# Transformer layer with convolution, retention, dilated attention and feed-forward branches

A Trainium2 kernel in Tile, and a series of changes to it. Each change is traced through the code, then its result is given.

The kernel projects 16 token tiles with split float32r matmuls, feeds a gated convolution and a retention recurrence, and stores attention queries, keys and values in DRAM tiles. `attention(p)` then serves three head pairs: `build(p, c)` fills 512-column quarters of `qs`, `khi` and `klo`, and `branch4`, `branch1` and `branch16` read them at dilations 4, 1 and 16. A list `todo` of countdown entries, advanced by `tick` after each of the 24 `attend` calls of a pass, interleaves builds, the three stages of `combine` and, in the last pass, early loads for the output projection. The output projection and a squared-ReLU feed-forward finish two column halves, with weights passing through shared pool slots. The framework orders accesses to a tile as the code writes them, so the order in which `tick` runs entries decides which values a reader sees.

## The inputs

The reference program's inputs, by name, type and shape:

~~~text
x: float32 [1, 2048, 1024]
norm1_g: float32 [1, 1024]
w_in: float32 [1, 1024, 2816]
conv_w: float32 [1, 31, 256]
conv_b: float32 [1, 256]
conv_g: float32 [1, 256]
ret_g: float32 [1, 384]
q_g: float32 [1, 64]
k_g: float32 [1, 64]
w_out: float32 [1, 1024, 1024]
norm2_g: float32 [1, 1024]
w_ff1: float32 [1, 1024, 4096]
w_ff2: float32 [1, 4096, 1024]
rel_bias: float32 [32, 6]
~~~

## The kernel

This version passes the check below.

~~~python
import math
from contextlib import ExitStack
import numpy as np
import concourse.bass as bass
from concourse import mybir
from concourse._compat import with_exitstack
F32 = mybir.dt.float32
F32R = mybir.dt.float32r
I32 = mybir.dt.int32
AF = mybir.ActivationFunctionType
ALU = mybir.AluOpType
AX = mybir.AxisListType
PSUM = bass.MemoryType.PSUM
DRAM = bass.MemoryType.DRAM
P = 128
D = 1024
KT = D // P
S = 2048
NT = S // P
FF = 4096
NF = FF // P
CONV = 256
TAPS = 31
HEADS = 6
W3 = 384
EPS = 1e-6
DILS = (1, 4, 16)
BIG = 1e30
TW = 384
HALF = 1024
GRP = 2
LEAD = 2
GAP = 2
WB = 8
LATER = 1000
CONV_A = (1, 0, 1, 0, 1)
CH = 512
@with_exitstack
def kernel_body(ctx, tc, x, xT, w_in, g1, g2, conv_w, conv_b, conv_g, ret_g, qk_g,
                             w_out, w_ff1, w_ff2, rel_bias, ident_c, bands_c, rope_c, decay_c,
                             causal_c, groups_c, outT):
    nc = tc.nc
    const = ctx.enter_context(tc.tile_pool(name="const", bufs=1))
    small = ctx.enter_context(tc.tile_pool(name="small", bufs=4))
    dram = ctx.enter_context(tc.tile_pool(name="dram", bufs=1, space=DRAM))
    qkT_d = [[dram.tile([P, 2, CH], F32, name=f"qkT_d{p}_{c}") for c in range(4)] for p in range(3)]
    v_d = dram.tile([S, W3], F32, name="v_d")
    o_d = [[dram.tile([S, 132], F32, name=f"o_d{b}_{p}") for p in range(3)] for b in range(3)]
    mix_d = [[dram.tile([P, HALF], F32, name=f"mix_d{k}_{h}") for h in range(2)] for k in range(KT)]
    band_d = dram.tile([HEADS * 3, P * TW], F32, name="band_d")
    def load_const(src, shape, name):
        t = const.tile(shape, F32, name=name)
        nc.sync.dma_start(out=t[:], in_=src)
        return t
    ident = load_const(ident_c, [P, P], "ident")
    ones = const.tile([P, 1], F32, name="ones")
    nc.vector.memset(ones[:], 1.0)
    g1t = load_const(g1, [P, KT], "g1t")
    g2t = load_const(g2, [P, KT], "g2t")
    rstd = const.tile([P, NT], F32, name="rstd")
    rhalf = const.tile([P, NT], F32, name="rhalf")
    power = const.tile([P, 1], F32, name="power")
    nc.vector.memset(power[:], -0.5)
    def rsqrt(y, x, n):
        nc.gpsimd.tensor_tensor(out=y, in0=x, in1=power[:].to_broadcast([P, n]), op=ALU.pow)
    def bc(ap, shape, axis):
        return ap.unsqueeze(axis).to_broadcast(shape)
    psA = ctx.enter_context(tc.tile_pool(name="psA", bufs=2, space=PSUM))
    consA = ctx.enter_context(tc.tile_pool(name="consA", bufs=1))
    stage = ctx.enter_context(tc.tile_pool(name="stage", bufs=3))
    proj = ExitStack()
    cv1 = proj.enter_context(tc.tile_pool(name="cv1", bufs=1))
    wp = proj.enter_context(tc.tile_pool(name="wp", bufs=48))
    hp = proj.enter_context(tc.tile_pool(name="hp", bufs=6))
    xp = proj.enter_context(tc.tile_pool(name="xp", bufs=2))
    first = ExitStack()
    rp = first.enter_context(tc.tile_pool(name="rp", bufs=2))
    glu = ExitStack()
    cvw = glu.enter_context(tc.tile_pool(name="cvw", bufs=16, side="right"))
    cvp = glu.enter_context(tc.tile_pool(name="cvp", bufs=2, side="right"))
    def load_a(src, shape, name, pool=consA):
        t = pool.tile(shape, F32, name=name)
        nc.sync.dma_start(out=t[:], in_=src)
        return t
    def split_weights(c0, n, pool, tag):
        hi, lo = [], []
        for k0 in range(0, KT, 2):
            raw = stage.tile([P, 2, 512], F32, tag="raw", name=f"wraw{c0}_{k0}")
            nc.sync.dma_start(out=raw[:, :, :n],
                              in_=w_in[k0 * P:(k0 + 2) * P, c0:c0 + n].rearrange("(u p) c -> p u c", p=P))
            for u in range(2):
                k = k0 + u
                a = pool.tile([P, n], F32R, tag=tag, name=f"whi{c0}_{k}")
                b = pool.tile([P, n], F32R, tag=tag, name=f"wlo{c0}_{k}")
                nc.scalar.activation(out=a[:], in_=raw[:, u, :n], func=AF.Copy, scale=g1t[:, k:k + 1])
                nc.vector.scalar_tensor_tensor(out=b[:], in0=raw[:, u, :n], scalar=g1t[:, k:k + 1],
                                               in1=a[:].bitcast(F32), op0=ALU.mult, op1=ALU.subtract)
                hi.append(a)
                lo.append(b)
        return hi, lo
    xsrc = xT.rearrange("(k p) t -> p k t", p=P)
    def load_x(i):
        xs = xp.tile([P, KT, P], F32, tag="xs", name="xs")
        nc.sync.dma_start(out=xs[:], in_=xsrc[:, :, P * i:P * (i + 1)])
        return xs
    def load_xn(i):
        xn = cvp.tile([P, D], F32, tag="xn", name="xn", bufs=1)
        nc.sync.dma_start(out=xn[:], in_=x[i * P:(i + 1) * P, :])
        return xn
    def split_x(xs):
        hh = hp.tile([P, KT, P], F32R, tag="h", name="hh")
        hl = hp.tile([P, KT, P], F32R, tag="h", name="hl")
        nc.scalar.activation(out=hh[:], in_=xs[:], func=AF.Copy)
        nc.vector.tensor_tensor(out=hl[:], in0=xs[:], in1=hh[:].bitcast(F32), op=ALU.subtract)
        return hh, hl
    def gemm(ps, hs, ws):
        hh, hl = hs
        wh, wl = ws
        for k in range(KT):
            for m, (a, b) in enumerate(((hh, wh), (hh, wl), (hl, wh))):
                nc.tensor.matmul(ps, a[:, k, :], b[k][:], start=(k == 0 and m == 0), stop=(k == KT - 1 and m == 2))
    def bias_bands():
        rb = cv1.tile([33, HEADS], F32, name="rb")
        nc.vector.memset(rb[:], 1.0)
        nc.sync.dma_start(out=rb[0:32, :], in_=rel_bias)
        for b in range(3):
            bands = rp.tile([33, TW], F32, tag="rqk", name="bands")
            nc.sync.dma_start(out=bands[:], in_=bands_c[:, b, :])
            for h in range(HEADS):
                pb = psA.tile([P, 512], F32, tag="pt", name="pb")
                nc.tensor.matmul(pb[:, :TW], rb[:, h:h + 1].to_broadcast([33, P]), bands[:],
                                 start=True, stop=True)
                bt = rp.tile([P, TW], F32, tag="rtmp", name="bt")
                nc.scalar.activation(out=bt[:], in_=pb[:, :TW], func=AF.Copy)
                nc.sync.dma_start(out=band_d[h * 3 + b].rearrange("(q w) -> q w", w=TW), in_=bt[:])
    x_first = [load_x(0)]
    w_conv = split_weights(0, 2 * CONV, cvw, "cw")
    xn_first = [load_xn(0)]
    x_first.append(load_x(1))
    xn_first.append(load_xn(1))
    w_ret = [split_weights(512 + g * W3, W3, wp, "w") for g in range(3)]
    bias_bands()
    cwt = load_a(conv_w, [P, 2, TAPS], "cwt", cv1)
    cbt = load_a(conv_b, [P, 2], "cbt", cv1)
    cgh = load_a(conv_g, [P, 2], "cgh", cv1)
    nc.vector.tensor_scalar(out=cgh[:], in0=cgh[:], scalar1=0.5, scalar2=None, op0=ALU.mult)
    grp = load_a(groups_c[:, 0:2], [P, 2], "grp", cv1)
    cbufs = []
    gq = load_a(qk_g[0], [P, 64], "gq")
    gk = load_a(qk_g[1], [P, 64], "gk")
    nc.vector.scalar_tensor_tensor(out=gq[:], in0=gq[:], scalar=-0.125, in1=gk[:],
                                   op0=ALU.mult, op1=ALU.mult)
    decay = load_a(decay_c, [P, 4, HEADS], "decay")
    causal = load_a(causal_c, [P, P], "causal")
    blocks4 = load_a(groups_c[:, 2:6], [P, 4], "blocks4")
    retg = load_a(ret_g, [P, W3], "retg")
    st8 = consA.tile([P, 2, 64], F32, name="st8")
    nc.vector.memset(st8[:], 0.0)
    def conv_chunk(c):
        cbuf = cbufs[c]
        accs = [cv1.tile([P, CH], F32, tag=f"acc{j}", name=f"acc{j}")[:] for j in range(2)]
        for w in range(TAPS):
            for j in range(2):
                src = cbuf[:, j, w:w + CH]
                if w == 0:
                    nc.vector.tensor_scalar(out=accs[j], in0=src, scalar1=cwt[:, j, 0:1],
                                            scalar2=cbt[:, j:j + 1], op0=ALU.mult, op1=ALU.add)
                else:
                    nc.vector.scalar_tensor_tensor(out=accs[j], in0=src, scalar=cwt[:, j, w:w + 1],
                                                   in1=accs[j], op0=ALU.mult, op1=ALU.add)
            if w % 3 == 2:
                yield
        for _ in range(2):
            yield
        pm = psA.tile([P, 512], F32, tag="o", name="pm")
        for j in range(2):
            sq = cv1.tile([P, CH], F32, tag="tc", name="sqc")[:]
            nc.scalar.activation(out=sq, in_=accs[j], func=AF.Square)
            for q in range(4):
                nc.tensor.matmul(pm[:, (j * 4 + q) * 2:(j * 4 + q) * 2 + 2], sq[:, q * P:(q + 1) * P],
                                 grp[:], start=True, stop=True)
        ms = small.tile([P, 16], F32, tag="msc", name="msc", bufs=2)
        nc.vector.tensor_scalar(out=ms[:], in0=pm[:, 0:16], scalar1=EPS, scalar2=None, op0=ALU.add)
        rc = small.tile([P, 16], F32, tag="rc", name="rc", bufs=2)
        rsqrt(rc[:], ms[:], 16)
        for _ in range(2):
            yield
        for j in range(2):
            pr = psA.tile([P, 512], F32, tag="pt", name="pr")
            for q in range(4):
                for g in range(2):
                    cc = (j * 4 + q) * 2 + g
                    nc.tensor.matmul(pr[g * 64:(g + 1) * 64, q * P:(q + 1) * P],
                                     rc[:, cc:cc + 1].to_broadcast([P, 64]), ident[:],
                                     start=True, stop=True)
            hn = accs[j]
            nc.vector.scalar_tensor_tensor(out=hn, in0=accs[j], scalar=cgh[:, j:j + 1], in1=pr[:],
                                           op0=ALU.mult, op1=ALU.mult)
            th = cv1.tile([P, CH], F32, tag="tc", name="thc")[:]
            nc.scalar.activation(out=th, in_=hn, func=AF.Tanh)
            nc.vector.scalar_tensor_tensor(out=th, in0=th, scalar=1.0, in1=hn,
                                           op0=ALU.add, op1=ALU.mult)
            nc.sync.dma_start(out=mix_d[j][c // 2][:, (c % 2) * CH:(c % 2 + 1) * CH], in_=th)
        yield
    def conv_part(i):
        xs = x_first[i] if i < 2 else load_x(i)
        hs = split_x(xs)
        xn = xn_first[i] if i < 2 else load_xn(i)
        ms = small.tile([P, 1], F32, tag="ms1", name="ms")
        nc.scalar.activation(out=xn[:], in_=xn[:], func=AF.Square, accum_out=ms[:])
        nc.vector.tensor_scalar(out=ms[:], in0=ms[:], scalar1=1.0 / D, scalar2=EPS, op0=ALU.mult, op1=ALU.add)
        rsqrt(rstd[:, i:i + 1], ms[:], 1)
        nc.vector.tensor_scalar(out=rhalf[:, i:i + 1], in0=rstd[:, i:i + 1], scalar1=0.5, scalar2=None,
                                op0=ALU.mult)
        ps = psA.tile([P, 512], F32, tag="mm", name="ps")
        gemm(ps[:], hs, w_conv)
        aa = cvp.tile([P, CONV], F32, tag="aa", name="aa")
        nc.scalar.activation(out=aa[:], in_=ps[:, 0:CONV], func=AF.Copy, scale=rhalf[:, i:i + 1])
        th = cvp.tile([P, CONV], F32, tag="th", name="th")
        nc.scalar.activation(out=th[:], in_=ps[:, CONV:2 * CONV], func=AF.Tanh, scale=rhalf[:, i:i + 1])
        nc.vector.scalar_tensor_tensor(out=aa[:], in0=th[:], scalar=1.0, in1=aa[:],
                                       op0=ALU.add, op1=ALU.mult)
        pt = psA.tile([P, 512], F32, tag="pt", name="ptc")
        for j in range(2):
            nc.tensor.transpose(pt[:, j * P:(j + 1) * P], aa[:, j * P:(j + 1) * P], ident[:])
        if i % 4 == 0:
            cbuf = cv1.tile([P, 2, TAPS - 1 + CH], F32, tag="cbuf", name="cbuf", bufs=2)
            if i == 0:
                nc.vector.memset(cbuf[:, :, 0:TAPS - 1], 0.0)
            else:
                nc.gpsimd.tensor_copy(out=cbuf[:, :, 0:TAPS - 1], in_=cbufs[-1][:, :, CH:CH + TAPS - 1])
            cbufs.append(cbuf)
        t0 = TAPS - 1 + (i % 4) * P
        nc.scalar.activation(out=cbufs[-1][:, :, t0:t0 + P],
                             in_=pt[:, 0:2 * P].rearrange("p (j t) -> p j t", j=2), func=AF.Copy)
        return hs
    def retain(i, hs):
        rs = rstd[:, i:i + 1]
        rt = rp.tile([P, 2, 2, 32], F32, tag="rt", name="rt")
        nc.sync.dma_start(out=rt[:], in_=rope_c[i * P:(i + 1) * P])
        ps = psA.tile([P, 512], F32, tag="mm", name="ps")
        gemm(ps[:, :W3], hs, w_ret[0])
        raw = rp.tile([P, W3], F32, tag="raw", name="rraw", bufs=1)
        nc.scalar.activation(out=raw[:], in_=ps[:, :W3], func=AF.Copy, scale=rs)
        qk = rp.tile([P, W3], F32, tag="rqk", name="rqk")
        tmp = rp.tile([P, W3], F32, tag="rtmp", name="rtmp")
        r4 = raw[:].rearrange("p (s h d) -> p s h d", s=2, h=HEADS)
        q4 = qk[:].rearrange("p (s h d) -> p s h d", s=2, h=HEADS)
        t4 = tmp[:].rearrange("p (s h d) -> p s h d", s=2, h=HEADS)
        nc.vector.tensor_tensor(out=q4, in0=r4, in1=bc(rt[:, 0], [P, 2, HEADS, 32], 2), op=ALU.mult)
        for s in range(2):
            for e in range(2):
                nc.vector.tensor_tensor(out=t4[:, s, :, e::2], in0=r4[:, s, :, 1 - e::2],
                                        in1=bc(rt[:, 1, s, e::2], [P, HEADS, 16], 1), op=ALU.mult)
        nc.vector.tensor_tensor(out=qk[:], in0=qk[:], in1=tmp[:], op=ALU.add)
        yield
        ps = psA.tile([P, 512], F32, tag="mm", name="ps")
        gemm(ps[:, :W3], hs, w_ret[1])
        vv = rp.tile([P, W3], F32, tag="rv", name="rv")
        v3 = vv[:].rearrange("p (h d) -> p h d", h=HEADS)
        nc.scalar.activation(out=vv[:], in_=ps[:, :W3], func=AF.Copy, scale=rs)
        nc.vector.tensor_tensor(out=v3, in0=v3, in1=bc(decay[:, 0], [P, HEADS, 64], 2), op=ALU.mult)
        yield
        ps = psA.tile([P, 512], F32, tag="mm", name="ps")
        gemm(ps[:, :W3], hs, w_ret[2])
        sg = rp.tile([P, W3], F32, tag="rg", name="rg")
        th = rp.tile([P, W3], F32, tag="rtmp", name="rth")
        nc.scalar.activation(out=sg[:], in_=ps[:, :W3], func=AF.Copy, scale=rhalf[:, i:i + 1])
        nc.scalar.activation(out=th[:], in_=ps[:, :W3], func=AF.Tanh, scale=rhalf[:, i:i + 1])
        nc.vector.scalar_tensor_tensor(out=sg[:], in0=th[:], scalar=1.0, in1=sg[:], op0=ALU.add, op1=ALU.mult)
        nc.gpsimd.tensor_tensor(out=sg[:], in0=sg[:], in1=retg[:], op=ALU.mult)
        yield
        pt = psA.tile([P, 512], F32, tag="pt", name="ptr")
        for s in range(2):
            nc.tensor.transpose(pt[:, s * P:(s + 1) * P], qk[:, s * 192:s * 192 + P], ident[:])
            nc.tensor.transpose(pt[0:64, (2 + s) * P:(3 + s) * P], qk[:, s * 192 + P:s * 192 + 192], ident[:])
        kT = rp.tile([P, 2, P], F32, tag="rkT", name="rkT", bufs=1)
        nc.scalar.activation(out=kT[:, 0, :], in_=pt[:, P:2 * P], func=AF.Copy)
        nc.scalar.activation(out=kT[0:64, 1, :], in_=pt[0:64, 3 * P:4 * P], func=AF.Copy)
        qm = rp.tile([P, HEADS, P], F32, tag="rqm", name="rqm", bufs=1)
        for h in range(HEADS):
            n, c = (P, 0) if h < 4 else (64, 2 * P)
            nc.scalar.activation(out=qm[0:n, h, :], in_=pt[0:n, c:c + P], func=AF.Copy,
                                 scale=blocks4[0:n, h % 4:h % 4 + 1])
        sm = rp.tile([P, HEADS, P], F32, tag="rsm", name="rsm", bufs=1)
        for a, (h0, h1, n) in enumerate(((0, 4, P), (4, 6, 64))):
            sp = psA.tile([P, 512], F32, tag="s", name="rsp")
            w = (h1 - h0) * P
            nc.tensor.matmul(sp[:, :w], kT[0:n, a, :], qm[0:n, h0:h1, :], start=True, stop=True)
            nc.vector.tensor_tensor(out=sm[:, h0:h1, :], in0=sp[:, :w].rearrange("p (a t) -> p a t", t=P),
                                    in1=bc(causal[:], [P, h1 - h0, P], 1), op=ALU.mult)
        if i > 0:
            qT = rp.tile([P, 2, P], F32, tag="rqT", name="rqT", bufs=1)
            nc.scalar.activation(out=qT[:, 0, :], in_=pt[:, 0:P], func=AF.Copy)
            nc.scalar.activation(out=qT[0:64, 1, :], in_=pt[0:64, 2 * P:3 * P], func=AF.Copy)
            sd = rp.tile([P, HEADS, 64], F32, tag="rtmp", name="rsd")
            nc.vector.tensor_tensor(out=sd[:, 0:4, :], in0=bc(st8[:, 0, :], [P, 4, 64], 1),
                                    in1=bc(blocks4[:], [P, 4, 64], 2), op=ALU.mult)
            nc.vector.tensor_tensor(out=sd[0:64, 4:6, :], in0=bc(st8[0:64, 1, :], [64, 2, 64], 1),
                                    in1=bc(blocks4[0:64, 0:2], [64, 2, 64], 2), op=ALU.mult)
        yield
        po = psA.tile([P, 512], F32, tag="o", name="rpo")
        if i > 0:
            nc.tensor.matmul(po[:, 0:256], qT[:, 0, :], sd[:, 0:4, :], start=True, stop=False)
            nc.tensor.matmul(po[:, 256:W3], qT[0:64, 1, :], sd[0:64, 4:6, :], start=False, stop=False)
        for h in range(HEADS):
            nc.tensor.matmul(po[:, h * 64:(h + 1) * 64], sm[:, h, :], vv[:, h * 64:(h + 1) * 64],
                             start=(i == 0), stop=(i == 0 or h == HEADS - 1))
        if i < NT - 1:
            pk = psA.tile([P, 512], F32, tag="o", name="rpk")
            for h in range(HEADS):
                r = slice(32 * (h % 4), 32 * (h % 4) + 32)
                a = h // 4
                nc.tensor.matmul(pk[r, a * 64:(a + 1) * 64], qk[:, 192 + 32 * h:192 + 32 * h + 32],
                                 vv[:, h * 64:(h + 1) * 64], start=True, stop=True)
            for a in range(2):
                n = P if a == 0 else 64
                nc.vector.tensor_tensor(out=st8[0:n, a, :], in0=st8[0:n, a, :], in1=pk[0:n, a * 64:(a + 1) * 64],
                                        op=ALU.add)
                nc.vector.tensor_scalar(out=st8[0:n, a, :], in0=st8[0:n, a, :], scalar1=decay[0:n, 3, a:a + 1],
                                        scalar2=None, op0=ALU.mult)
        sq = rp.tile([P, W3], F32, tag="rtmp", name="rsq")
        nc.scalar.activation(out=sq[:], in_=po[:, :W3], func=AF.Square)
        ss = small.tile([P, HEADS], F32, tag="rss", name="rss")
        nc.vector.tensor_reduce(out=ss[:], in_=sq[:].rearrange("p (h d) -> p h d", h=HEADS), axis=AX.X, op=ALU.add)
        nc.vector.tensor_tensor(out=ss[:], in0=ss[:], in1=decay[:, 2], op=ALU.mult)
        nc.vector.tensor_scalar(out=ss[:], in0=ss[:], scalar1=EPS, scalar2=None, op0=ALU.add)
        rr = small.tile([P, HEADS], F32, tag="rrr", name="rrr")
        rsqrt(rr[:], ss[:], HEADS)
        nc.vector.tensor_tensor(out=rr[:], in0=rr[:], in1=decay[:, 1], op=ALU.mult)
        ro = rp.tile([P, W3], F32, tag="ro", name="ro", bufs=1)
        nc.vector.tensor_tensor(out=ro[:].rearrange("p (h d) -> p h d", h=HEADS),
                                in0=po[:, :W3].rearrange("p (h d) -> p h d", h=HEADS),
                                in1=bc(rr[:], [P, HEADS, 64], 2), op=ALU.mult)
        nc.gpsimd.tensor_tensor(out=ro[:], in0=ro[:], in1=sg[:], op=ALU.mult)
        pt = psA.tile([P, 512], F32, tag="pt", name="ptr2")
        for p in range(3):
            nc.tensor.transpose(pt[:, p * P:(p + 1) * P], ro[:, p * P:(p + 1) * P], ident[:])
        rm = rp.tile([P, 3, P], F32, tag="rm", name="rm", bufs=1)
        nc.scalar.activation(out=rm[:], in_=pt[:, :W3].rearrange("p (a t) -> p a t", a=3), func=AF.Copy)
        t0 = (i % 8) * P
        for p in range(3):
            nc.sync.dma_start(out=mix_d[2 + p][i // 8][:, t0:t0 + P], in_=rm[:, p, :])
        yield
    conv_work = []
    def some_conv(n):
        at = tc.cur_priority
        tc.cur_priority = at + LATER
        while n and conv_work:
            if next(conv_work[0], "end") == "end":
                conv_work.pop(0)
            else:
                n -= 1
        tc.cur_priority = at
    hq = {}
    for i in range(NT):
        hq[i] = conv_part(i)
        if i % 4 == 3:
            conv_work.append(conv_chunk(i // 4))
        if i >= LEAD:
            for n, _ in enumerate(retain(i - LEAD, hq.pop(i - LEAD))):
                some_conv(CONV_A[n])
    glu.close()
    last = [retain(i, hq.pop(i)) for i in (NT - 2, NT - 1)]
    w_att = []
    for g in range(3):
        for t in last:
            next(t, None)
        w_att.append(split_weights(1664 + g * W3, W3, wp, "w"))
    hq = {i: split_x(load_x(i)) for i in range(2)}
    for t in last:
        for _ in t:
            some_conv(1)
    first.close()
    second = ExitStack()
    qkp = second.enter_context(tc.tile_pool(name="qkp", bufs=2, reuse_waits="tile"))
    stk = ExitStack()
    skp = stk.enter_context(tc.tile_pool(name="skp", bufs=1, side="right", reuse_waits="tile"))
    qs = [skp.tile([P, S], F32R, name=f"qs{h}") for h in range(2)]
    khi = [skp.tile([P, S], F32R, name=f"khi{h}") for h in range(2)]
    klo = [skp.tile([P, S], F32R, name=f"klo{h}") for h in range(2)]
    tabp = stk.enter_context(tc.tile_pool(name="tabp", bufs=1, side="right", reuse_waits="tile"))
    def band_table(p, b, full):
        w = 2 * P if full else P
        t = tabp.tile([P, 2, w], F32, tag=f"tab{b}", name="tab")
        for h in range(2):
            src = band_d[(2 * p + h) * 3 + b][127:127 + P * (TW - 1)].rearrange("(q w) -> q w", w=TW - 1)
            nc.sync.dma_start(out=t[:, h, :], in_=src[:, 2 * P - w:2 * P])
        return t
    def load_tables(p):
        return [band_table(p, b, b < 2) for b in range(3)]
    def build(p, c):
        cs = slice(c * CH, (c + 1) * CH)
        for h in range(2):
            raw = stage.tile([P, 2, CH], F32, tag="raw", name="qkraw")
            for u in range(2):
                nc.sync.dma_start(out=raw[u * 64:(u + 1) * 64], in_=qkT_d[p][c][h * 64:(h + 1) * 64])
            nc.scalar.activation(out=qs[h][:, cs], in_=raw[:, 0, :], func=AF.Copy)
            nc.scalar.activation(out=khi[h][:, cs], in_=raw[:, 1, :], func=AF.Copy)
            nc.gpsimd.tensor_tensor(out=qs[h][64:P, cs], in0=raw[64:P, 0, :], in1=qs[h][64:P, cs].bitcast(F32),
                                    op=ALU.subtract)
            nc.gpsimd.tensor_tensor(out=klo[h][:, cs], in0=raw[:, 1, :], in1=khi[h][:, cs].bitcast(F32),
                                    op=ALU.subtract)
    def att_part(i, hs):
        qk = []
        ss = small.tile([P, 2 * HEADS], F32, tag="ssq", name="ssq")
        for s in range(2):
            ps = psA.tile([P, 512], F32, tag="mm", name="ps")
            gemm(ps[:, :W3], hs, w_att[s])
            raw = qkp.tile([P, W3], F32, tag="raw", name="raw", bufs=4)
            nc.scalar.activation(out=raw[:], in_=ps[:, :W3], func=AF.Copy, scale=rstd[:, i:i + 1])
            sq = qkp.tile([P, W3], F32, tag="sqq", name="sqq")
            nc.scalar.activation(out=sq[:], in_=raw[:], func=AF.Square)
            nc.vector.tensor_reduce(out=ss[:, s * HEADS:(s + 1) * HEADS],
                                    in_=sq[:].rearrange("p (h d) -> p h d", h=HEADS), axis=AX.X, op=ALU.add)
            qk.append(raw)
            yield
        ps = psA.tile([P, 512], F32, tag="mm", name="ps")
        gemm(ps[:, :W3], hs, w_att[2])
        vt = qkp.tile([P, W3], F32, tag="vt", name="vt")
        nc.scalar.activation(out=vt[:], in_=ps[:, :W3], func=AF.Copy, scale=rstd[:, i:i + 1])
        nc.sync.dma_start(out=v_d[i * P:(i + 1) * P, :], in_=vt[:])
        ms = small.tile([P, 12], F32, tag="ms12", name="ms12")
        nc.vector.tensor_scalar(out=ms[:], in0=ss[:], scalar1=1.0 / 64, scalar2=EPS,
                                op0=ALU.mult, op1=ALU.add)
        rq = small.tile([P, 12], F32, tag="rq", name="rq")
        rsqrt(rq[:], ms[:], 12)
        for s in range(2):
            v3 = qk[s][:].rearrange("p (h d) -> p h d", h=HEADS)
            nc.vector.tensor_tensor(out=v3, in0=v3, in1=bc(rq[:, s * HEADS:(s + 1) * HEADS], [P, HEADS, 64], 2),
                                    op=ALU.mult)
            if s == 0:
                nc.vector.tensor_tensor(out=v3, in0=v3, in1=bc(gq[:], [P, HEADS, 64], 1), op=ALU.mult)
            pt = psA.tile([P, 512], F32, tag="pt", name="ptq")
            for p in range(3):
                nc.tensor.transpose(pt[:, p * P:(p + 1) * P], qk[s][:, p * P:(p + 1) * P], ident[:])
            tt = qkp.tile([P, 3, P], F32, tag="tt", name="tt")
            nc.scalar.activation(out=tt[:], in_=pt[:, :W3].rearrange("p (a t) -> p a t", a=3), func=AF.Copy)
            for p in range(3):
                nc.sync.dma_start(out=qkT_d[p][i // 4][:, s, (i % 4) * P:(i % 4 + 1) * P], in_=tt[:, p, :])
        yield
    pair = [att_part(i, hq.pop(i)) for i in range(2)]
    for n in range(4):
        for t in pair:
            next(t, None)
            some_conv(1)
        if n < 2:
            hq[2 + n] = split_x(load_x(2 + n))
    for i in range(2, NT):
        for n, _ in enumerate(att_part(i, hq.pop(i))):
            some_conv(1)
            if n == 0 and i + 2 < NT:
                hq[i + 2] = split_x(load_x(i + 2))
        if i % 4 == 1 and i > 4:
            build(0, i // 4 - 1)
        if i == 8:
            tabs = load_tables(0)
    some_conv(100)
    second.close()
    proj.close()
    att = ExitStack()
    lp = att.enter_context(tc.tile_pool(name="lp", bufs=4, side="right", reuse_waits="tile"))
    op = att.enter_context(tc.tile_pool(name="op", bufs=3, side="right", reuse_waits="tile"))
    cp = att.enter_context(tc.tile_pool(name="cp", bufs=2, side="right", reuse_waits="tile"))
    vp = att.enter_context(tc.tile_pool(name="vp", bufs=4, side="right", reuse_waits="tile"))
    actp = ctx.enter_context(tc.tile_pool(name="actp", bufs=16, reuse_waits="tile"))
    wcp = ctx.enter_context(tc.tile_pool(name="wcp", bufs=WB, reuse_waits="tile"))
    def split(src, pool, tag, shape):
        a = pool.tile(shape, F32R, tag=tag, name="hi_" + tag)
        b = pool.tile(shape, F32R, tag=tag, name="lo_" + tag)
        raw = stage.tile(shape, F32, tag="raw", name="rawc")
        nc.sync.dma_start(out=raw[:], in_=src)
        nc.scalar.activation(out=a[:], in_=raw[:], func=AF.Copy)
        nc.vector.tensor_tensor(out=b[:], in0=raw[:], in1=a[:].bitcast(F32), op=ALU.subtract)
        return a, b
    def load_mix(k, H):
        return split(mix_d[k][H][:], actp, "act", [P, HALF])
    def load_wout(d):
        return split(w_out[d], wcp, "w", [P, KT, P])
    turn = [0]
    def attend(tab, blocks, odst):
        orow = op.tile([P, 2, 132], F32, tag="orow", name="orow")
        w = tab.shape[2]
        one = all(len(v) == 1 for _, _, v in blocks)
        step = P if one else 256
        turn[0] += 1
        if one:
            sps = [psA.tile([P, 512], F32, tag=("s", "mm")[turn[0] % 2], name="sp")] * 2
            pts = [psA.tile([P, 512], F32, tag="pt", name="pt")] * 2
        else:
            sps = [psA.tile([P, 512], F32, tag=("s", "mm")[h], name="sp") for h in range(2)]
            pts = [psA.tile([P, 512], F32, tag="pt", name="pt") for _ in blocks]
        for h in range(2):
            sp = sps[h]
            o = h * 256 if one else 0
            for u, (qsl, ksl, vlist) in enumerate(blocks):
                c0, n = o + u * step, len(vlist) * P
                nc.tensor.matmul(sp[:, c0:c0 + n], qs[h][:, qsl], khi[h][:, ksl], start=True, stop=False)
                nc.tensor.matmul(sp[:, c0:c0 + n], qs[h][:, qsl], klo[h][:, ksl], start=False, stop=True)
        for h in range(2):
            sp = sps[h]
            o = h * 256 if one else 0
            for u, (qsl, ksl, vlist) in enumerate(blocks):
                nk = len(vlist)
                c0, n = o + u * step, nk * P
                lt = lp.tile([P, 256], F32, tag="lt", name="lt", bufs=8)
                nc.vector.tensor_tensor_reduce(out=lt[:, :n], in0=sp[:, c0:c0 + n], in1=tab[:, h, w - n:w],
                                               scale=1.0, scalar=3.0e38, op0=ALU.add, op1=ALU.min,
                                               accum_out=orow[:, u, 128 + h:129 + h])
                nc.scalar.activation(out=lt[:, :n], in_=lt[:, :n], func=AF.Exp, scale=-1.0,
                                     bias=orow[:, u, 128 + h:129 + h], accum_out=orow[:, u, 130 + h:131 + h])
                for c in range(nk):
                    q = (u * 2 + h) if one else h * nk + c
                    nc.tensor.transpose(pts[u][:, q * P:(q + 1) * P], lt[:, c * P:(c + 1) * P], ident[:])
        po = psA.tile([P, 512], F32, tag="o", name="po")
        for u, (qsl, ksl, vlist) in enumerate(blocks):
            nk = len(vlist)
            if u == 0 or not one:
                st = lp.tile([P, 512], F32, tag="st", name="st")
                n = 512 if one else 2 * nk * P
                if turn[0] % 2 == 0 if one else u == 0:
                    nc.scalar.activation(out=st[:, :n], in_=pts[u][:, :n], func=AF.Copy)
                else:
                    nc.vector.tensor_copy(out=st[:, :n], in_=pts[u][:, :n])
            for h in range(2):
                for c in range(nk):
                    q = (u * 2 + h) if one else h * nk + c
                    nc.tensor.matmul(po[:, u * P + h * 64:u * P + (h + 1) * 64], st[:, q * P:(q + 1) * P],
                                     vlist[c][:, h * 64:(h + 1) * 64], start=(c == 0), stop=(c == nk - 1))
        pv = po[:, 0:2 * P].rearrange("p (u c) -> p u c", u=2)
        if one:
            nc.vector.tensor_copy(out=orow[:, :, 0:P], in_=pv)
        else:
            nc.scalar.activation(out=orow[:, :, 0:P], in_=pv, func=AF.Copy)
        nc.sync.dma_start(out=odst, in_=orow[:])
    def combine(p, g):
        ot = cp.tile([P, 4, 3, 132], F32, tag="ot", name="ot", bufs=1)
        for b in range(3):
            nc.sync.dma_start(out=ot[:, :, b, :],
                              in_=o_d[b][p][g * CH:(g + 1) * CH, :].rearrange("(n k) c -> k n c", k=P))
        yield
        nm = ot[:, :, :, 128:130]
        mn = small.tile([P, 4, 2], F32, tag="mn", name="mn")
        nc.vector.tensor_reduce(out=mn[:], in_=nm.rearrange("p n b h -> p n h b"), axis=AX.X, op=ALU.min)
        e = small.tile([P, 4, 3, 2], F32, tag="e", name="e")
        for b in range(3):
            nc.vector.tensor_tensor(out=e[:, :, b, :], in0=mn[:], in1=nm[:, :, b, :], op=ALU.subtract)
        nc.scalar.activation(out=e[:], in_=e[:], func=AF.Exp)
        se = small.tile([P, 4, 3, 2], F32, tag="se", name="se")
        for b in range(3):
            nc.vector.tensor_tensor(out=se[:, :, b, :], in0=e[:, :, b, :], in1=ot[:, :, b, 130:132], op=ALU.mult)
        den = small.tile([P, 4, 2], F32, tag="den", name="den")
        nc.vector.tensor_reduce(out=den[:], in_=se[:].rearrange("p n b h -> p n h b"), axis=AX.X, op=ALU.add)
        nc.vector.reciprocal(out=den[:], in_=den[:])
        for b in range(3):
            nc.vector.tensor_tensor(out=e[:, :, b, :], in0=e[:, :, b, :], in1=den[:], op=ALU.mult)
        for n in range(4):
            ov = ot[:, n, :, 0:P].rearrange("p b (h d) -> p b h d", h=2)
            nc.vector.tensor_tensor(out=ov, in0=ov, in1=bc(e[:, n], [P, 3, 2, 64], 3), op=ALU.mult)
        mt = cp.tile([P, 4, P], F32, tag="mt", name="mt", bufs=1)
        nc.gpsimd.tensor_tensor(out=mt[:], in0=ot[:, :, 0, 0:P], in1=ot[:, :, 1, 0:P], op=ALU.add)
        nc.gpsimd.tensor_tensor(out=mt[:], in0=mt[:], in1=ot[:, :, 2, 0:P], op=ALU.add)
        yield
        pt = psA.tile([P, 512], F32, tag="o", name="ptm")
        for n in range(4):
            nc.tensor.transpose(pt[:, n * P:(n + 1) * P], mt[:, n, :], ident[:])
        mo = cp.tile([P, 512], F32, tag="mo", name="mo", bufs=1)
        nc.scalar.activation(out=mo[:], in_=pt[:], func=AF.Copy)
        nc.sync.dma_start(out=mix_d[5 + p][g // 2][:, (g % 2) * 512:(g % 2 + 1) * 512], in_=mo[:])
    todo = []
    def tick():
        for x in todo:
            x[0] -= 1
        due = [x for x in todo if x[0] <= 0]
        todo[:] = [x for x in todo if x[0] > 0]
        for x in due:
            x[1]()
    def add_combine(delay, p, g):
        c = combine(p, g)
        for n in range(3):
            todo.append([delay + n * GAP, lambda: next(c, None)])
    def attention(p):
        pc = slice(p * P, (p + 1) * P)
        tab1, tab4, tab16 = load_tables(p) if p else tabs
        v16 = v_d[:, pc].rearrange("(k r) c -> k r c", r=16)
        o16 = o_d[2][p].rearrange("(k r) c -> k r c", r=16)
        v4 = v_d[:, pc].rearrange("(m k r) c -> r k m c", k=P, r=4)
        o4 = o_d[1][p].rearrange("(m k r) c -> r k m c", k=P, r=4)
        v1 = v_d[:, pc].rearrange("(n k) c -> k n c", k=P)
        o1 = o_d[0][p].rearrange("(n k) c -> k n c", k=P)
        v16t = [None]
        def branch16(r0):
            if r0 % 4 == 0:
                v16t[0] = vp.tile([P, 4, P], F32, tag="v", name="v16")
                nc.sync.dma_start(out=v16t[0][:], in_=v16[:, r0:r0 + 4, :])
            blocks = []
            for r in (r0, r0 + 1):
                sl = slice(r, r + 16 * P - 15, 16)
                blocks.append((sl, sl, [v16t[0][:, r % 4, :]]))
            attend(tab16, blocks, o16[:, r0:r0 + 2, :])
        def branch4(half, r):
            m0 = 2 * half
            lo0 = max(m0 - 1, 0)
            vt = vp.tile([P, 4, P], F32, tag="v", name="v4")
            nc.sync.dma_start(out=vt[:, :m0 + 2 - lo0, :], in_=v4[r][:, lo0:m0 + 2, :])
            blocks = []
            for m in (m0, m0 + 1):
                lo = max(m - 1, 0)
                q0 = 512 * m + r
                blocks.append((slice(q0, q0 + 4 * P - 3, 4), slice(512 * lo + r, q0 + 4 * P - 3, 4),
                               [vt[:, mm - lo0, :] for mm in range(lo, m + 1)]))
            attend(tab4, blocks, o4[r][:, m0:m0 + 2, :])
        def branch1(n):
            n0 = max(n - 1, 0)
            vt = vp.tile([P, 4, P], F32, tag="v", name="v1")
            nc.sync.dma_start(out=vt[:, :n + 2 - n0, :], in_=v1[:, n0:n + 2, :])
            blocks = []
            for nn in (n, n + 1):
                lo = max(nn - 1, 0)
                blocks.append((slice(nn * P, (nn + 1) * P), slice(lo * P, (nn + 1) * P),
                               [vt[:, m - n0, :] for m in range(lo, nn + 1)]))
            attend(tab1, blocks, o1[:, n:n + 2, :])
        if p:
            todo.append([1, lambda: build(p, 2)])
            todo.append([4, lambda: build(p, 3)])
        else:
            build(0, 3)
        for r in range(4):
            branch4(0, r)
            tick()
        for n in range(0, 8, 2):
            branch1(n)
            tick()
        for r0 in range(0, 16, 2):
            branch16(r0)
            tick()
        add_combine(2, p, 0)
        add_combine(4, p, 1)
        if p < 2:
            todo.append([3, lambda: build(p + 1, 0)])
        for r in range(4):
            branch4(1, r)
            tick()
        for n in range(8, 16, 2):
            branch1(n)
            if p < 2 and n == 10:
                build(p + 1, 1)
            if n == 10:
                add_combine(2, p, 2)
            tick()
        add_combine(2, p, 3)
    mix0, wout0 = [], []
    def ahead(k, d):
        at = tc.cur_priority
        tc.cur_priority = at + LATER
        if k is not None:
            mix0.append(load_mix(k, 0))
        if d is not None:
            wout0.append(load_wout(d))
        tc.cur_priority = at
    for p in range(3):
        if p == 2:
            for k in range(7):
                todo.append([8 + 2 * k, lambda k=k: ahead(k, None)])
            todo.append([21, lambda: ahead(None, 0)])
            todo.append([23, lambda: ahead(None, 1)])
            todo.append([25, lambda: ahead(7, 2)])
        attention(p)
    while todo:
        tick()
    att.close()
    stk.close()
    x1p = ctx.enter_context(tc.tile_pool(name="x1p", bufs=8, side="right", reuse_waits="tile"))
    tp = ctx.enter_context(tc.tile_pool(name="tp", bufs=2, side="right", reuse_waits="tile"))
    hidp = ctx.enter_context(tc.tile_pool(name="hidp", bufs=8, side="right", reuse_waits="tile"))
    wxp = ctx.enter_context(tc.tile_pool(name="wxp", bufs=2, side="right", reuse_waits="tile"))
    turn = [0]
    def bank(name):
        turn[0] += 1
        return psA.tile([P, CH], F32, tag=("mm", "s", "pt", "o")[turn[0] % 4], name=name)
    def mm3(ps, w, wsel, act, csel, first, last):
        for m, (a, b) in enumerate(((0, 0), (0, 1), (1, 0))):
            nc.tensor.matmul(ps, w[a][wsel], act[b][csel], start=(first and m == 0), stop=(last and m == 2))
    for H in range(2):
        mix = mix0 if H == 0 else [load_mix(k, H) for k in range(KT)]
        x1, h2 = [], []
        ssum = [tp.tile([P, CH], F32, tag="ssum", name=f"ssum{c}") for c in range(2)]
        for d in range(KT):
            wo = wout0[d] if H == 0 and d < len(wout0) else load_wout(d)
            xt = x1p.tile([P, HALF], F32, tag="x1", name=f"x1_{d}")
            nc.sync.dma_start(out=xt[:], in_=xT[d * P:(d + 1) * P, H * HALF:(H + 1) * HALF])
            for c in range(2):
                cs = slice(c * CH, (c + 1) * CH)
                ps = bank("psc")
                for k in range(KT):
                    mm3(ps[:], wo, (slice(None), k, slice(None)), mix[k], (slice(None), cs), k == 0, k == KT - 1)
                nc.vector.tensor_tensor(out=xt[:, cs], in0=xt[:, cs], in1=ps[:], op=ALU.add)
                if d == 0:
                    nc.scalar.activation(out=ssum[c][:], in_=xt[:, cs], func=AF.Square)
                else:
                    sq = tp.tile([P, CH], F32, tag="sq", name="sq2")
                    nc.scalar.activation(out=sq[:], in_=xt[:, cs], func=AF.Square)
                    nc.gpsimd.tensor_tensor(out=ssum[c][:], in0=ssum[c][:], in1=sq[:], op=ALU.add)
            x1.append(xt)
        for k in range(KT):
            hh = actp.tile([P, HALF], F32R, tag="act", name=f"h2h{k}")
            hl = actp.tile([P, HALF], F32R, tag="act", name=f"h2l{k}")
            nc.scalar.activation(out=hh[:], in_=x1[k][:], func=AF.Copy, scale=g2t[:, k:k + 1])
            nc.vector.scalar_tensor_tensor(out=hl[:], in0=x1[k][:], scalar=g2t[:, k:k + 1],
                                           in1=hh[:].bitcast(F32), op0=ALU.mult, op1=ALU.subtract)
            h2.append((hh, hl))
        rb = tp.tile([P, HALF], F32, tag="rb", name="rb", bufs=1)
        for c in range(2):
            pm = bank("pm2")
            for q in range(4):
                nc.tensor.matmul(pm[:, q:q + 1], ssum[c][:, q * P:(q + 1) * P], ones[:], start=True, stop=True)
            ms = small.tile([P, 4], F32, tag="ms4", name="ms4")
            nc.vector.tensor_scalar(out=ms[:], in0=pm[:, 0:4], scalar1=1.0 / D, scalar2=EPS,
                                    op0=ALU.mult, op1=ALU.add)
            r2 = small.tile([P, 4], F32, tag="r2", name="r2")
            rsqrt(r2[:], ms[:], 4)
            pr = bank("pr2")
            for q in range(4):
                nc.tensor.matmul(pr[:, q * P:(q + 1) * P], r2[:, q:q + 1].to_broadcast([P, P]), ident[:],
                                 start=True, stop=True)
            nc.scalar.activation(out=rb[:, c * CH:(c + 1) * CH], in_=pr[:], func=AF.Copy)
        def ff1(g):
            hid, w2 = [], []
            for f in range(g * GRP, (g + 1) * GRP):
                w1 = split(w_ff1[f], wxp if f % GRP == 0 else wcp, "w", [P, KT, P])
                hh = hidp.tile([P, HALF], F32R, tag="hid", name="hidh")
                hl = hidp.tile([P, HALF], F32R, tag="hid", name="hidl")
                for c in range(2):
                    cs = slice(c * CH, (c + 1) * CH)
                    ps = bank("psf")
                    for k in range(KT):
                        mm3(ps[:], w1, (slice(None), k, slice(None)), h2[k], (slice(None), cs), k == 0, k == KT - 1)
                    r = tp.tile([P, CH], F32, tag="r", name="r")
                    nc.vector.scalar_tensor_tensor(out=r[:], in0=ps[:], scalar=0.0, in1=rb[:, cs],
                                                   op0=ALU.max, op1=ALU.mult)
                    nc.gpsimd.tensor_tensor(out=r[:], in0=r[:], in1=r[:], op=ALU.mult)
                    nc.scalar.activation(out=hh[:, cs], in_=r[:], func=AF.Copy)
                    nc.vector.tensor_tensor(out=hl[:, cs], in0=r[:], in1=hh[:, cs].bitcast(F32), op=ALU.subtract)
                hid.append((hh, hl))
                w2.append(split(w_ff2[f * P:(f + 1) * P, :], wcp, "w", [P, D]))
            return hid, w2
        def ff2(g, hid, w2):
            for d in range(KT):
                for c in range(2):
                    cs = slice(c * CH, (c + 1) * CH)
                    ps = bank("pso")
                    for u in range(GRP):
                        mm3(ps[:], w2[u], (slice(None), slice(d * P, (d + 1) * P)), hid[u], (slice(None), cs),
                            u == 0, u == GRP - 1)
                    nc.vector.tensor_tensor(out=x1[d][:, cs], in0=x1[d][:, cs], in1=ps[:], op=ALU.add)
                if g == NF // GRP - 1:
                    nc.sync.dma_start(out=outT[d * P:(d + 1) * P, H * HALF:(H + 1) * HALF], in_=x1[d][:])
        ahead = ff1(0)
        for g in range(NF // GRP):
            cur = ahead
            if g + 1 < NF // GRP:
                ahead = ff1(g + 1)
            ff2(g, *cur)
def _shape_constants():
    ident = np.eye(P, dtype=np.float32)
    bands = np.zeros((33, 3, TW), np.float32)
    c = np.arange(TW)
    dist = 255 - c
    valid = (dist >= 0) & (dist <= P)
    for b, dil in enumerate(DILS):
        n = np.clip(dist, 0, P) * dil
        nf = np.maximum(n, 1).astype(np.float32)
        large = 16 + (np.log(nf / np.float32(16)) / np.float32(math.log(128)) * np.float32(16)).astype(np.int32)
        bucket = np.where(n < 16, n, np.minimum(large, 31))
        bands[bucket, b, c] = -1.0
        bands[:, b, ~valid] = 0.0
        bands[32, b, ~valid] = BIG
    inv = (1.0 / (np.float32(10000.0) ** np.linspace(0, 1, 16, dtype=np.float32))).astype(np.float32)
    ang = (np.arange(S, dtype=np.float32)[:, None] * inv[None, :]).astype(np.float64)
    cos, sin = np.repeat(np.cos(ang), 2, axis=1), np.repeat(np.sin(ang), 2, axis=1)
    sin[:, 0::2] *= -1.0
    ks = 32.0 ** -0.5
    rope = np.stack([np.stack([cos, cos * ks], 1), np.stack([sin, sin * ks], 1)], 1).astype(np.float32)
    lg = np.log(1.0 - 2.0 ** (-5.0 - np.arange(HEADS)))
    j = np.arange(P)[:, None] + 1.0
    decay = np.zeros((P, 4, HEADS), np.float32)
    decay[:, 0] = np.exp(-lg * j)
    decay[:, 1] = np.exp(lg * j)
    decay[:, 2] = np.exp(2 * lg * j) / 64.0
    for p in range(P):
        decay[p, 3, 0] = np.exp(lg[p // 32] * P)
        if p < 64:
            decay[p, 3, 1] = np.exp(lg[4 + p // 32] * P)
    causal = np.triu(np.ones((P, P), np.float32))
    groups = np.zeros((P, 6), np.float32)
    groups[np.arange(P), 2 + np.arange(P) // 32] = 1.0
    groups[:64, 0] = 1.0 / 64
    groups[64:, 1] = 1.0 / 64
    return ident, bands, rope, decay, causal, groups
def _layout(x, norm1_g, w_in, conv_w, conv_b, conv_g, ret_g, q_g, k_g, w_out, norm2_g, w_ff1, w_ff2, rel_bias):
    a = {}
    a["x"] = x[0]
    a["xT"] = x[0].T
    a["w_in"] = w_in[0]
    a["g1"] = norm1_g[0].reshape(KT, P).T
    a["g2"] = norm2_g[0].reshape(KT, P).T
    a["conv_w"] = conv_w[0].T.reshape(2, P, TAPS).transpose(1, 0, 2)
    a["conv_b"] = conv_b[0].reshape(2, P).T
    a["conv_g"] = conv_g[0].reshape(2, P).T
    a["ret_g"] = np.broadcast_to(ret_g[0][None], (P, W3))
    a["qk_g"] = np.broadcast_to(np.stack([q_g[0], k_g[0]])[:, None], (2, P, 64))
    a["w_out"] = w_out[0].reshape(KT, P, KT, P).transpose(2, 1, 0, 3)
    a["w_ff1"] = w_ff1[0].reshape(KT, P, NF, P).transpose(2, 1, 0, 3)
    a["w_ff2"] = w_ff2[0]
    a["rel_bias"] = rel_bias
    for name, v in zip(("ident_c", "bands_c", "rope_c", "decay_c", "causal_c", "groups_c"), _shape_constants()):
        a[name] = v
    return {k: np.ascontiguousarray(v) for k, v in a.items()}
def kernel(**inputs):
    import concourse.bacc as bacc
    import concourse.tile as tile
    from concourse.bass_utils import run_bass_kernel_spmd
    nc = bacc.Bacc("TRN2", target_bir_lowering=False, num_devices=1)
    arrays = _layout(**{k: np.asarray(v) for k, v in inputs.items()})
    args = [nc.dram_tensor(n, v.shape, mybir.dt.from_np(v.dtype), kind="ExternalInput").ap()
            for n, v in arrays.items()]
    out = nc.dram_tensor("outT", (D, S), F32, kind="ExternalOutput").ap()
    with tile.TileContext(nc) as tc:
        kernel_body(tc, *args, out)
    r = run_bass_kernel_spmd(nc, [arrays], core_ids=[0])
    return np.ascontiguousarray(r.results[0]["outT"].T)[None]
~~~

## The check

Each version is built for the chip and then run in the instruction-level simulator with its race detector on. The run must end, and the outputs must be finite and agree with the reference within bounds. A version can fail by a data race (a PSUM bank conflict among them), a semaphore race, a deadlock, NaN or inf, wrong values, a read of memory that it has not written, or a refusal by the build. The simulator fills memory that was never written with NaN and refuses most reads of bytes that still belong to an earlier tile. Tile gives a tile its slot at its first write; tiles of one tag take their slots in the order in which the code first writes them, while other ready work may be reordered; a deadlock over slots is found when the kernel is built.

## Change 1, to the kernel above

~~~diff
--- before.py
+++ after.py
@@ -59,10 +59,19 @@
     g2t = load_const(g2, [P, KT], "g2t")
     rstd = const.tile([P, NT], F32, name="rstd")
     rhalf = const.tile([P, NT], F32, name="rhalf")
-    power = const.tile([P, 1], F32, name="power")
-    nc.vector.memset(power[:], -0.5)
     def rsqrt(y, x, n):
-        nc.gpsimd.tensor_tensor(out=y, in0=x, in1=power[:].to_broadcast([P, n]), op=ALU.pow)
+        b = small.tile([P, n], I32, tag=f"nb{n}", name="nb")
+        t = small.tile([P, n], F32, tag=f"nt{n}", name="nt")
+        nc.vector.tensor_scalar(out=b[:], in0=x.bitcast(I32), scalar1=1, scalar2=None,
+                                op0=ALU.logical_shift_right)
+        nc.vector.tensor_scalar(out=y.bitcast(I32), in0=b[:], scalar1=-1, scalar2=0x5F3759DF,
+                                op0=ALU.mult, op1=ALU.add)
+        for _ in range(3):
+            nc.vector.tensor_tensor(out=t[:], in0=y, in1=x, op=ALU.mult)
+            nc.vector.scalar_tensor_tensor(out=t[:], in0=t[:], scalar=-0.5, in1=y,
+                                           op0=ALU.mult, op1=ALU.mult)
+            nc.vector.scalar_tensor_tensor(out=y, in0=t[:], scalar=1.5, in1=y,
+                                           op0=ALU.add, op1=ALU.mult)
     def bc(ap, shape, axis):
         return ap.unsqueeze(axis).to_broadcast(shape)
     psA = ctx.enter_context(tc.tile_pool(name="psA", bufs=2, space=PSUM))
@@ -170,8 +179,6 @@
                                                    in1=accs[j], op0=ALU.mult, op1=ALU.add)
             if w % 3 == 2:
                 yield
-        for _ in range(2):
-            yield
         pm = psA.tile([P, 512], F32, tag="o", name="pm")
         for j in range(2):
             sq = cv1.tile([P, CH], F32, tag="tc", name="sqc")[:]
@@ -183,8 +190,7 @@
         nc.vector.tensor_scalar(out=ms[:], in0=pm[:, 0:16], scalar1=EPS, scalar2=None, op0=ALU.add)
         rc = small.tile([P, 16], F32, tag="rc", name="rc", bufs=2)
         rsqrt(rc[:], ms[:], 16)
-        for _ in range(2):
-            yield
+        yield
         for j in range(2):
             pr = psA.tile([P, 512], F32, tag="pt", name="pr")
             for q in range(4):
@@ -379,16 +385,6 @@
     qs = [skp.tile([P, S], F32R, name=f"qs{h}") for h in range(2)]
     khi = [skp.tile([P, S], F32R, name=f"khi{h}") for h in range(2)]
     klo = [skp.tile([P, S], F32R, name=f"klo{h}") for h in range(2)]
-    tabp = stk.enter_context(tc.tile_pool(name="tabp", bufs=1, side="right", reuse_waits="tile"))
-    def band_table(p, b, full):
-        w = 2 * P if full else P
-        t = tabp.tile([P, 2, w], F32, tag=f"tab{b}", name="tab")
-        for h in range(2):
-            src = band_d[(2 * p + h) * 3 + b][127:127 + P * (TW - 1)].rearrange("(q w) -> q w", w=TW - 1)
-            nc.sync.dma_start(out=t[:, h, :], in_=src[:, 2 * P - w:2 * P])
-        return t
-    def load_tables(p):
-        return [band_table(p, b, b < 2) for b in range(3)]
     def build(p, c):
         cs = slice(c * CH, (c + 1) * CH)
         for h in range(2):
@@ -453,8 +449,6 @@
                 hq[i + 2] = split_x(load_x(i + 2))
         if i % 4 == 1 and i > 4:
             build(0, i // 4 - 1)
-        if i == 8:
-            tabs = load_tables(0)
     some_conv(100)
     second.close()
     proj.close()
@@ -533,6 +527,13 @@
         else:
             nc.scalar.activation(out=orow[:, :, 0:P], in_=pv, func=AF.Copy)
         nc.sync.dma_start(out=odst, in_=orow[:])
+    def band_table(p, b, full):
+        w = 2 * P if full else P
+        t = cp.tile([P, 2, w], F32, tag="tab", name="tab", bufs=3)
+        for h in range(2):
+            src = band_d[(2 * p + h) * 3 + b][127:127 + P * (TW - 1)].rearrange("(q w) -> q w", w=TW - 1)
+            nc.sync.dma_start(out=t[:, h, :], in_=src[:, 2 * P - w:2 * P])
+        return t
     def combine(p, g):
         ot = cp.tile([P, 4, 3, 132], F32, tag="ot", name="ot", bufs=1)
         for b in range(3):
@@ -571,17 +572,18 @@
     def tick():
         for x in todo:
             x[0] -= 1
-        due = [x for x in todo if x[0] <= 0]
-        todo[:] = [x for x in todo if x[0] > 0]
-        for x in due:
-            x[1]()
+        while todo and todo[0][0] <= 0:
+            todo.pop(0)[1]()
     def add_combine(delay, p, g):
         c = combine(p, g)
         for n in range(3):
             todo.append([delay + n * GAP, lambda: next(c, None)])
+        todo.sort(key=lambda x: x[0])
     def attention(p):
         pc = slice(p * P, (p + 1) * P)
-        tab1, tab4, tab16 = load_tables(p) if p else tabs
+        tab4 = band_table(p, 1, True)
+        tab1 = band_table(p, 0, True)
+        tab16 = band_table(p, 2, False)
         v16 = v_d[:, pc].rearrange("(k r) c -> k r c", r=16)
         o16 = o_d[2][p].rearrange("(k r) c -> k r c", r=16)
         v4 = v_d[:, pc].rearrange("(m k r) c -> r k m c", k=P, r=4)
@@ -649,22 +651,7 @@
                 add_combine(2, p, 2)
             tick()
         add_combine(2, p, 3)
-    mix0, wout0 = [], []
-    def ahead(k, d):
-        at = tc.cur_priority
-        tc.cur_priority = at + LATER
-        if k is not None:
-            mix0.append(load_mix(k, 0))
-        if d is not None:
-            wout0.append(load_wout(d))
-        tc.cur_priority = at
     for p in range(3):
-        if p == 2:
-            for k in range(7):
-                todo.append([8 + 2 * k, lambda k=k: ahead(k, None)])
-            todo.append([21, lambda: ahead(None, 0)])
-            todo.append([23, lambda: ahead(None, 1)])
-            todo.append([25, lambda: ahead(7, 2)])
         attention(p)
     while todo:
         tick()
@@ -682,11 +669,11 @@
         for m, (a, b) in enumerate(((0, 0), (0, 1), (1, 0))):
             nc.tensor.matmul(ps, w[a][wsel], act[b][csel], start=(first and m == 0), stop=(last and m == 2))
     for H in range(2):
-        mix = mix0 if H == 0 else [load_mix(k, H) for k in range(KT)]
+        mix = [load_mix(k, H) for k in range(KT)]
         x1, h2 = [], []
         ssum = [tp.tile([P, CH], F32, tag="ssum", name=f"ssum{c}") for c in range(2)]
         for d in range(KT):
-            wo = wout0[d] if H == 0 and d < len(wout0) else load_wout(d)
+            wo = load_wout(d)
             xt = x1p.tile([P, HALF], F32, tag="x1", name=f"x1_{d}")
             nc.sync.dma_start(out=xt[:], in_=xT[d * P:(d + 1) * P, H * HALF:(H + 1) * HALF])
             for c in range(2):
~~~

The change computes `rsqrt` by Newton steps on the vector engine, shortens `conv_chunk`'s yields, moves the band tables into `cp`, makes `tick` pop due entries from the head of a `todo` that `add_combine` sorts, and drops the early loads. Two things are to be checked: whether `build(p, 2)` and `build(p, 3)` precede `branch16`'s reads, and whether `rsqrt`'s integer seed converges within bounds.

When `attention(1)` or `attention(2)` starts, `add_combine(2, p, 3)` has left five sorted entries with delays 1, 2, 3, 4 and 6, and the two builds are appended behind them with 1 and 4. `tick` pops the five at ticks 1, 2, 3, 4 and 6, and at tick 6 the builds, at -5 and -2, follow in the same loop. Ticks 1 to 8 belong to `branch4(0, r)` and `branch1`, which read columns below 1024. `branch16` begins after tick 8, so both builds precede it. `build(p + 1, 0)`, appended unsorted with 3, is sorted to the head by `add_combine(2, p, 2)` and runs at tick 22, before the next pass reads its columns.

The Trainium skill ("DVE: scalar operands, raw-bit mode, write accounting and state across instructions") states that logical shifts are exact. The `mult` and `add` run in fp32 ("VectorE: DVE Perf Modes" in the Trainium skill). Rounding `b`, `0x5F3759DF` and the sum costs at most 32 + 64 + 64 = 160 units of 2^-23, about 2e-5, beside the seed's own 3.5 per cent. Each step turns an error e into about 1.5e²: 0.0018, 5e-6, then 4e-11, below fp32 rounding. `EPS` keeps every `x` positive and normal.

Verdict: it passes the check.

Result: the version passed the check.

## Change 2, on top of change 1

~~~diff
--- before.py
+++ after.py
@@ -660,7 +660,6 @@
     x1p = ctx.enter_context(tc.tile_pool(name="x1p", bufs=8, side="right", reuse_waits="tile"))
     tp = ctx.enter_context(tc.tile_pool(name="tp", bufs=2, side="right", reuse_waits="tile"))
     hidp = ctx.enter_context(tc.tile_pool(name="hidp", bufs=8, side="right", reuse_waits="tile"))
-    wxp = ctx.enter_context(tc.tile_pool(name="wxp", bufs=2, side="right", reuse_waits="tile"))
     turn = [0]
     def bank(name):
         turn[0] += 1
@@ -714,7 +713,7 @@
         def ff1(g):
             hid, w2 = [], []
             for f in range(g * GRP, (g + 1) * GRP):
-                w1 = split(w_ff1[f], wxp if f % GRP == 0 else wcp, "w", [P, KT, P])
+                w1 = split(w_ff1[f], wcp, "w", [P, KT, P])
                 hh = hidp.tile([P, HALF], F32R, tag="hid", name="hidh")
                 hl = hidp.tile([P, HALF], F32R, tag="hid", name="hidl")
                 for c in range(2):
~~~

The change removes the pool `wxp` and takes every `w1` pair in `ff1` from `wcp`, beside the `w2` pairs. Two things are to be checked: whether the live `w1` and `w2` tiles of two successive groups fit the `WB` slots of `wcp` at every first write, and whether the matmuls that release a `w1` pair can finish without waiting on a later write to `wcp`.

`ff1` writes `wcp` in the order `w1`, `w2`, `w1`, `w2`, two tiles each, and `ff1(g + 1)` precedes `ff2(g, *cur)`. On entering `ff1(g + 1)`, the two `w2` pairs of group g hold 4 of the `WB = 8` slots. The first `w1` makes 6 and the first `w2` makes 8. Slots are taken from the pool's free ones, so the second `w1` takes the slots of the first `w1`, giving 4 + 2 + 2 = 8. The second `w2` takes those of the second `w1`, giving 4 + 4 = 8. `ff2(g)` then frees 4 before `ff1(g + 2)` writes. Every first write finds its slots.

A `w1` pair is released by its 2 x 8 x 3 = 48 matmuls, which are written before the `w2` split that follows. They read `h2` and that pair, and write banks drained into `r` and `hid`. The 8 slots of `hidp` hold the four tiles of each of two groups, and earlier ones are freed by an earlier `ff2`. `stage` likewise waits only on earlier splits. No release waits on a later write to `wcp`, so no circle of slots forms.

Verdict: it passes the check.

Result: the version passed the check.

## Change 3, to the kernel above

~~~diff
--- before.py
+++ after.py
@@ -571,10 +571,8 @@
     def tick():
         for x in todo:
             x[0] -= 1
-        due = [x for x in todo if x[0] <= 0]
-        todo[:] = [x for x in todo if x[0] > 0]
-        for x in due:
-            x[1]()
+        while todo and todo[0][0] <= 0:
+            todo.pop(0)[1]()
     def add_combine(delay, p, g):
         c = combine(p, g)
         for n in range(3):
~~~

The change makes `tick` run entries only from the head of `todo`, stopping at the first that is not due, while entries stay in append order. Two things are to be checked: whether `combine` has written `mix_d[7][0]` before `ahead(7, 2)` loads it, and whether `build(2, 2)` and `build(2, 3)` are issued before `branch16` of `attention(2)` reads `qs`, `khi` and `klo`.

On entering the last pass, `todo` holds five `combine` entries left by `attention(1)`, then ten `ahead` entries with delays 8 to 25, then `build(2, 2)` and `build(2, 3)`. After tick 16, `add_combine(2, p, 0)` and `add_combine(4, p, 1)` append six entries behind all of these. The five leftovers are gone by tick 6, and the `ahead` entries leave the head at ticks 8, 10 and so on to 20, 21, 23 and 25. Until `ahead(7, 2)` pops at tick 25, nothing behind it can run. No stage of `combine(2, 0)` or `combine(2, 1)` has therefore been issued, and these are the only writers of `mix_d[7][0]`. `load_mix(7, 0)` reads all 128 x 1024 elements before any write, so every one is NaN.

The builds, with delays 1 and 4, also wait until tick 25, while `branch16` occupies ticks 9 to 16. Its columns 1024 to 2047 still hold pair 1. That is a second fault, but those values are finite and raise nothing; they could show only in the final comparison, after the NaN load has stopped the simulation.

Verdict: it produces NaN or inf.

Result: the version produced NaN or inf.

~~~text
NonfiniteError: mix_d7_0_99 has 131072 nan elements, 100%
~~~

## Change 4, on top of change 1

~~~diff
--- before.py
+++ after.py
@@ -651,7 +651,22 @@
                 add_combine(2, p, 2)
             tick()
         add_combine(2, p, 3)
+    mix0, wout0 = [], []
+    def ahead(k, d):
+        at = tc.cur_priority
+        tc.cur_priority = at + LATER
+        if k is not None:
+            mix0.append(load_mix(k, 0))
+        if d is not None:
+            wout0.append(load_wout(d))
+        tc.cur_priority = at
     for p in range(3):
+        if p == 2:
+            for k in range(7):
+                todo.append([8 + 2 * k, lambda k=k: ahead(k, None)])
+            todo.append([21, lambda: ahead(None, 0)])
+            todo.append([23, lambda: ahead(None, 1)])
+            todo.append([25, lambda: ahead(7, 2)])
         attention(p)
     while todo:
         tick()
~~~

The change restores `ahead` and its `todo` entries for the last pass of `attention`, while the output projection still makes its own `load_mix` and `load_wout` calls. Two things are to be checked: whether `build(2, 2)` and `build(2, 3)`, appended after those entries, run before `branch16` reads their columns, and whether tiles kept in `mix0` and `wout0` return their `actp` and `wcp` slots.

Before `attention(2)`, `todo` holds five `combine` entries with delays 1, 2, 3, 4 and 6, then ten `ahead` entries with 8 to 25. `attention` appends `build(2, 2)` with 1 and `build(2, 3)` with 4 behind them, and nothing sorts there. The loop `while todo and todo[0][0] <= 0` stops at each `ahead` entry that is not due, and by tick 16 has reached only `ahead(4, None)`. The eight `branch16` calls, ticks 9 to 16, therefore read `slice(r, r + 16 * P - 15, 16)` with columns 1024 to 2047 still holding pair 1. Only `add_combine(2, p, 0)` sorts the builds, at -15 and -12, to the head; tick 17 runs them, after `branch4(1, 0)` has read the old columns too.

The tiles in `mix0` and `wout0` are accessed only by their own `split`, so their slots return after its subtract; the Python lists add no accessor.

The old columns are finite, and the accesses are ordered as written, so no race or NaN arises. Causal masking spares rows below 1024; rows from 1024 on carry scores of the wrong heads through `w_out` into the output.

Verdict: it gives wrong values.

Result: the version gave wrong values.

~~~text
output 0 (1, 2048, 1024): relative error 3.778e-02 (under 2e-2 is asked for); farthest at (0, 1707, 754): -16.781925201416016 for -73.72840118408203
~~~

## Change 5, to the kernel above

~~~diff
--- before.py
+++ after.py
@@ -571,14 +571,13 @@
     def tick():
         for x in todo:
             x[0] -= 1
-        due = [x for x in todo if x[0] <= 0]
-        todo[:] = [x for x in todo if x[0] > 0]
-        for x in due:
-            x[1]()
+        while todo and todo[0][0] <= 0:
+            todo.pop(0)[1]()
     def add_combine(delay, p, g):
         c = combine(p, g)
         for n in range(3):
             todo.append([delay + n * GAP, lambda: next(c, None)])
+        todo.sort(key=lambda x: x[0])
     def attention(p):
         pc = slice(p * P, (p + 1) * P)
         tab1, tab4, tab16 = load_tables(p) if p else tabs
@@ -665,6 +664,7 @@
             todo.append([21, lambda: ahead(None, 0)])
             todo.append([23, lambda: ahead(None, 1)])
             todo.append([25, lambda: ahead(7, 2)])
+            todo.sort(key=lambda x: x[0])
         attention(p)
     while todo:
         tick()
~~~

The change makes `tick` pop due entries from the head of `todo` and sorts `todo` in `add_combine` and after the `ahead` entries are appended. Two things are to be checked: whether `ahead(7, 2)` runs after `combine` has written both column ranges of `mix_d[7][0]`, and whether the `build` entries that `attention` appends reach the head before `branch16` reads `qs`, `khi` and `klo`.

`combine(2, 0)` and `combine(2, 1)` are queued after tick 16 with last delays 6 and 8, and `add_combine` sorts them among the remaining `ahead` entries. Their final stages, which write columns 0 to 511 and 512 to 1023 of `mix_d[7][0]`, run at ticks 22 and 24. `ahead(7, 2)` runs at tick 25, the first of `while todo`. Its load follows both writes.

The new sort beside the `ahead` entries runs before `attention(2)` is called. `attention` then appends `build(2, 2)` with 1 and `build(2, 3)` with 4 at the tail, behind delays 1, 2, 3, 4, 6 and 8 to 25. No sort follows until `add_combine(2, p, 0)`, after tick 16. `tick` takes only the head, which at tick 16 is `ahead(4, None)`, so both builds are overdue and unissued through ticks 9 to 16. All eight `branch16` calls read columns 1024 to 2047 of `qs`, `khi` and `klo` as pair 1 left them, and `branch4(1, 0)` does so before tick 17 runs the builds. The scores are finite but belong to other heads, so output rows from 1024 on are wrong.

Verdict: it gives wrong values.

Result: the version gave wrong values.

~~~text
output 0 (1, 2048, 1024): relative error 3.778e-02 (under 2e-2 is asked for); farthest at (0, 1707, 754): -16.781835556030273 for -73.72840118408203
~~~
